# A change to a kernel

A Trainium2 kernel in raw Bass. Each change is traced through the code before it is run; then its result is given, and at the end why.

## The inputs

From the reference program:

~~~python
D_MODEL = 1024
BATCH = 1
SEQ = 256
DEPTH = 1
D_MIX = D_MODEL
RWKV_WIDTH = D_MIX // 2
RWKV_HEAD_DIM = 64
RWKV_HEADS = RWKV_WIDTH // RWKV_HEAD_DIM
DECAY_LORA = 64
ICLR_LORA = 64
GATE_LORA = 128
GLA_V_WIDTH = D_MIX - RWKV_WIDTH
GLA_HEADS = 4
GLA_DV = GLA_V_WIDTH // GLA_HEADS
GLA_DK = GLA_DV // 2
GLA_K_WIDTH = GLA_HEADS * GLA_DK
GLA_GATE_LORA = 16
GLA_TAU = 16.0
GLA_CHUNK = 16
N_GROUPS = 4
EXPERTS_PER_GROUP = 8
N_EXPERTS = N_GROUPS * EXPERTS_PER_GROUP
TOP_K = 2
D_EXPERT = 512
MOE_BLOCK = 128
RMS_EPS = 1e-6
RWKV_GN_EPS = 64e-5
RWKV_SPLITS = (RWKV_WIDTH, RWKV_WIDTH, RWKV_WIDTH, DECAY_LORA, DECAY_LORA, ICLR_LORA, ICLR_LORA, GATE_LORA)
GLA_SPLITS = (GLA_K_WIDTH, GLA_K_WIDTH, GLA_V_WIDTH, GLA_GATE_LORA, GLA_GATE_LORA, GLA_V_WIDTH)
RWKV_COLS = sum(RWKV_SPLITS)
D_IN_PROJ = RWKV_COLS + sum(GLA_SPLITS)
DEPTH_2 = 2
N_EVEN = (DEPTH_2 + 1) // 2
N_ODD = DEPTH_2 // 2
Q_BLOCK = 128
EPS = 1e-6
SB_HEADS = 8
SB_HEAD_DIM = 64
MLA_HEADS = 8
def setup_inputs(seed=0):
    out = dict(first_inputs(seed))
    for name, value in second_inputs(seed + 1).items():
        if name != "x":
            out[name + "_2"] = value
    return out
def setup_inputs(seed=0):
    import zlib
    import numpy as np
    out = dict(_drawn_inputs(seed))
    spreads = {}
    factors = {'rw_ln_b': 4.122,
     'moe_b_coarse': 3.5,
     'moe_b_fine': 3.016,
     'att_q_latent_norm_2': 5.425,
     'att_kv_latent_norm_2': 3.754,
     'att_q_norm_2': 3.385,
     'att_k_norm_2': 4.162,
     'ssm_norm_2': 42.958,
     'ssm_a_re_2': 200.0,
     'dffn_norm_2': 5.68,
     'moe_norm_2': 4.348,
     'ssm_a_im_2': 2.9,
     'ssm_log_dt_2': 2.913,
     'ssm_b_re_2': 2.863,
     'ssm_b_im_2': 3.255,
     'ssm_c_re_2': 2.995,
     'ssm_c_im_2': 2.827}
    for name, (base, spread) in spreads.items():
        noise = np.random.default_rng([zlib.crc32(name.encode()), seed]).standard_normal(out[name].shape)
        drawn = base * np.exp(spread * noise) if base else spread * noise
        out[name] = jnp.asarray(drawn.astype(out[name].dtype))
    for name, factor in factors.items():
        out[name] = (out[name] * factor).astype(out[name].dtype)
    return out
~~~

## The kernel

This version passes the check below. Parts that the changes do not touch are left out, as marked.

~~~python
from contextlib import ExitStack
import numpy as np
import concourse.bass as bass
from concourse import mybir
F32 = mybir.dt.float32
ALU = mybir.AluOpType
ACT = mybir.ActivationFunctionType
AXX = mybir.AxisListType.X
P = 128
T = 256
TT = T // P
D = 1024
KT = D // P
# ... lines 14 to 16 left out
NH = 8
# ... lines 18 to 35 left out
FC = 512
NFC = F2 // FC
# ... lines 38 to 56 left out
    same = (r // CH) == (c // CH)
# ... lines 58 to 92 left out
        self.banks, self.filled, self.emptied = banks, filled, emptied
        self.at, n = {}, 0
# ... lines 95 to 100 left out
    def claim(self, pe, n):
        if n >= 4:
            pe.wait_ge(self.emptied, n - 3)
        return self.banks[n % 4]
    def take(self, eng, n):
        eng.wait_ge(self.filled, n + 1)
        return self.banks[n % 4]
    def landed(self, eng, n):
        eng.wait_ge(self.emptied, n + 1)
# ... lines 110 to 116 left out
    def settle(self):
        if self.n:
            self.eng.wait_ge(self.sem, self.n)
def block_kernel(nc, a, out):
    ctx = ExitStack()
    with ctx:
        def sb(name, shape, dt=F32, stack=None):
            return (stack or ctx).enter_context(nc.sbuf_tensor(name, shape, dt))
# ... lines 125 to 130 left out
        xn = sb("xn", [P, TT, D])
        hT = sb("hT", [P, KT, T])
        st = sb("st", [P, 96])
        slot = [sb(f"slot{i}", [P, KT, FC]) for i in range(3)]
        def pcol(name, i=0, n=1):
            o = PAR[name][0] + i
            return par[:, o:o + n]
# ... lines 138 to 176 left out
        Vt = hT[:, 0:4, :].rearrange("p a b -> p (a b)").rearrange("p (t w) -> p t w", t=TT)
        kds = hT[:, 4:8, :]
        Yr = xn[:, :, 0:W]
# ... lines 180 to 197 left out
        S = sb("S", [P, NCH, 4, HD], stack=rw)
# ... lines 199 to 207 left out
        qh = xn[:, :, 0:NH * MQK].rearrange("p t (h c) -> p t h c", h=NH)
# ... lines 209 to 213 left out
        sqr = sb("sqr", [P, NH * MQK], stack=att)
        stt = sb("stt", [P, 8, NH], stack=att)
        za = wq_up[:, :, :].rearrange("p a b -> p (a b)").rearrange("p (a b) -> p a b", a=3)
        lf = wkv_up[:, 0:2 * T].rearrange("p (a b) -> p a b", a=2)
        wT = wkv_up[:, 2 * T:4 * T].rearrange("p (a b) -> p a b", a=2)
# ... lines 219 to 234 stand in the diff
        ffn = ExitStack()
        sg = sb("sg", [P, 2, T], stack=ffn)
        hact = sb("hact", [P, 2, 4, T], stack=ffn)
        wr = sb("wr", [P, KT, 48], stack=ffn)
        lg = sb("lg", [P, TT, 36], stack=ffn)
        lm = sb("lm", [P, TT, 32], stack=ffn)
        top = sb("top", [P, TT, 8], stack=ffn)
        wexp = sb("wexp", [P, TT, N_E1], stack=ffn)
        msk = sb("msk", [P, TT, N_E1], stack=ffn)
        rank = sb("rank", [P, TT, N_E1], stack=ffn)
        cnt = sb("cnt", [P, 2], stack=ffn)
        over = sb("over", [P, 1], mybir.dt.int32, stack=ffn)
        sel = sb("sel", [P, 2, TT, CAP], stack=ffn)
        selT = sb("selT", [CAP, T], stack=ffn)
        xgT = sb("xgT", [P, 2, KT, CAP], stack=ffn)
        sgx = sb("sgx", [CAP, FC], stack=ffn)
        hsb = sb("hsb", [CAP, FC], stack=ffn)
        hTs = sb("hTs", [P, 4, CAP], stack=ffn)
        yacc = sb("yacc", [CAP, D], stack=ffn)
        ffn.close()
# ... lines 255 to 258 left out
        ssm_in = sem("ssm_in")
        router_in = sem("router_in")
        slot_in = [sem(f"slot_in{i}") for i in range(6)]
        v_filled, v_emptied = sem("v_filled"), sem("v_emptied")
# ... lines 263 to 277 left out
        mixed = sem("mixed")
# ... lines 279 to 297 left out
        s5_arg = sem("s5_arg")
        s5_val = sem("s5_val")
        s5_mat = sem("s5_mat")
        s5_h = sem("s5_h")
# ... lines 302 to 306 left out
        inv_items = 4 + 4 + 2 + (NLEV - 1) * 2 + (NLEV - 2) * 2 + (NLEV - 1) * 2 + 4
        V = Ring(psum[0:4], v_filled, v_emptied, [
            ("ln1", 4), ("gl_z", 2)]
            + [(f"gl{d}_{n}", c) for d in range(DIRS) for n, c in (("q", 2), ("h", 2), ("y", 2))]
            + [("rw_p", 8), ("kk", 2)]
# ... lines 312 to 318 stand in the diff
            ("vt", 2)]
            + [(f"rw{d}_{n}", c) for d in range(DIRS) for n, c in (("lora", 4), ("t0", 8), ("t1", 8))]
            + [("sqk", 4), ("sv", 2), ("lat", 2), ("headsT", 8)]
            + [(f"st{h}", 1) for h in range(HP)]
            + [(f"ml{h}", c) for h in range(HP) for c in (3,)]
            + [("ffn", 4 * NFC), ("glu", 4)])
        class Experts:
# ... lines 326 to 339 left out
            def items(self, first, last):
                out = []
                for c in range(self.nfc):
                    out += [f"gate{c}"] + [f"hT{c}"] * (not (first and c == 0)) + [f"up{c}"]
# ... lines 344 to 363 left out
        for n, i in (("g0", 0), ("g1", 1), ("g2", 2), ("g3", 0), ("r0", 1), ("r1", 2), ("r2", 0), ("r3", 1),
# ... lines 365 to 371 left out
        for u in range(NFC):
# ... lines 373 to 378 left out
        moe2 = Experts("moe2", N_E2, NFC, N_E1 + NFC, moe2_use, S_.at["glu"] + 3)
        def either(eng, x, dense, gathered):
            eng.wait_ge(route_known, 1 if x is moe1 else 2)
            flag = eng.value_load(over[0:1, 0:1], min_val=0, max_val=1)
            with eng.If(flag > 0):
# ... lines 384 to 389 stand in the diff
            return slot[i]
        win = a["w_in"][0].rearrange("(t p) n -> p t n", p=P)
        ROOTS = ["ln1", "gla", "kk", "gn", "ln2", "lnf", "att", "lat", "heads", "dffn", "ssm", "moe"]
        NORMS = ["ln1", "ln2", "att", "dffn", "ssm", "moe"]
        block = ctx.enter_context(nc.Block())
        @block.sync
        def _(sp):
            def load(name, src, ring=None, item=None):
                if isinstance(ring, Ring):
                    sp.wait_ge(ring.filled, item + 1)
                elif ring is not None:
                    sp.wait_ge(ring, item)
                i, n = loads[name]
                sp.dma_start(slot[i][:, 0:src.shape[1], 0:src.shape[2]], src).then_inc(slot_in[i], 16)
            sp.dma_start(x_sb[:], a["x"][0].rearrange("(t p) d -> p t d", p=P)).then_inc(x_in, 16)
            sp.dma_start(par[:], a["par"]).then_inc(misc_in, 16)
            sp.dma_start(con[:], a["con"]).then_inc(misc_in, 16)
            load("g0", win[:, :, GL_Q:GL_Q + 512])
            load("g1", win[:, :, GL_V:GL_V + 512])
            load("g2", win[:, :, GL_GATE:GL_GATE + 32])
            sp.dma_start(rows[:], a["rows"].partition_broadcast(P)).then_inc(misc_in, 16)
            sp.dma_start(gw2[:], a["gw2"]).then_inc(misc_in, 16)
# ... lines 412 to 415 left out
            sp.wait_ge(mixed, 1)
            sp.dma_start(w2[:], a["w2"]).then_inc(lora_in, 16)
            sp.dma_start(a2[:], a["a2"]).then_inc(lora_in, 16)
            sp.dma_start(g2[:], a["rw_g2"][0]).then_inc(lora_in, 16)
# ... lines 420 to 423 left out
            def unit(parity, gate, up, down, vwait, swait):
                s = 3 * parity
                if vwait is not None:
                    sp.wait_ge(gu_read, vwait)
                sp.dma_start(slot[s][:], gate.rearrange("(t p) n -> p t n", p=P)).then_inc(slot_in[s], 16)
                sp.dma_start(slot[s + 1][:], up.rearrange("(t p) n -> p t n", p=P)).then_inc(slot_in[s + 1], 16)
                if swait is not None:
                    sp.wait_ge(down_read, swait)
                sp.dma_start(slot[s + 2][:].rearrange("p a b -> p (a b)").rearrange("p (t n) -> p t n", t=4),
                             down.rearrange("(t p) n -> p t n", p=P)).then_inc(slot_in[s + 2], 16)
            g1, u1, d1 = a["moe_w_gate"][0], a["moe_w_up"][0], a["moe_w_down"][0]
            sp.wait_ge(mixed, 2)
            sp.wait_ge(v_filled, V.at["wout"] + 4)
            sp.dma_start(wr[:, :, 0:36], a["wr1"].rearrange("(t p) n -> p t n", p=P)).then_inc(router_in, 16)
            unit(0, g1[0], u1[0], d1[0], None, None)
            unit(1, g1[1], u1[1], d1[1], None, None)
            with sp.Fori(1, N_E1 // 2) as i:
# ... lines 441 to 454 left out
            sp.wait_ge(mixed, 3)
            sp.dma_start(wq_up[:], a["att_w_q_up_2"][0].rearrange("(t p) n -> p t n", p=P)).then_inc(up_in, 16)
            sp.dma_start(wkv_up[:], a["att_w_kv_up_2"][0]).then_inc(up_in, 16)
            fg, fu, fd = a["dffn_w_gate_2"][0], a["dffn_w_up_2"][0], a["dffn_w_down_2"][0]
            for u in range(NFC):
                c = slice(u * FC, u * FC + FC)
                if u == 0:
                    vw, sw = None, None
                    sp.wait_ge(s_filled, S_.at["sv"] + 2)
# ... lines 464 to 475 stand in the diff
                i, _ = loads[n]
                sp.wait_ge(down_read, N_E1 + NFC - 1)
                sp.dma_start(slot[i][:].rearrange("p a b -> p (a b)").rearrange("p (t n) -> p t n", t=4),
                             glu[:, :, k * D:k * D + D]).then_inc(slot_in[i], 16)
            g2_, u2_, d2_ = a["moe_w_gate_2"][0], a["moe_w_up_2"][0], a["moe_w_down_2"][0]
            unit(0, g2_[0][:, 0:FC], u2_[0][:, 0:FC], d2_[0][0:FC, :], N_E1 + NFC, N_E1 + NFC)
            sp.wait_ge(v_emptied, V.at["glu"] + 4)
            sp.wait_ge(s_filled, S_.at["glu"] + 4)
            unit(1, g2_[0][:, FC:2 * FC], u2_[0][:, FC:2 * FC], d2_[0][FC:2 * FC, :], None, None)
            sp.dma_start(wr[:, :, 0:8], a["moe_router_2"][0].rearrange("(t p) n -> p t n", p=P)).then_inc(router_in, 16)
            with sp.Fori(1, N_E2 * NFC // 2) as i:
                for s in range(2):
                    n = 2 * i + s
                    e, c = n // NFC, (n % NFC) * FC
                    unit(s, g2_[bass.ds(e, 1), :, bass.ds(c, FC)].rearrange("o k n -> (o k) n"),
                         u2_[bass.ds(e, 1), :, bass.ds(c, FC)].rearrange("o k n -> (o k) n"),
                         d2_[bass.ds(e, 1), bass.ds(c, FC), :].rearrange("o k n -> (o k) n"),
                         N_E1 + NFC + n - 1, N_E1 + NFC + n - 1)
            sp.wait_ge(out_ready, 1)
            sp.dma_start(out[0].rearrange("(t p) d -> p t d", p=P), x_sb[:]).then_inc(out_done, 16)
            sp.wait_ge(out_done, 16)
        @block.tensor
        def _(pe):
            def mm(o, l, r, start=True, stop=True):
                return nc.tensor.matmul(o, l, r, start=start, stop=stop)
            def turn(n):
                for j in range(4):
                    b = V.claim(pe, n + j)
                    for k in range(2):
                        for t in range(TT):
                            c = (2 * j + k) * P
                            last = nc.tensor.transpose(b[:, k * T + t * P:k * T + t * P + P],
                                                       xn[:, t, c:c + P], ident)
                    last.then_inc(V.filled, 1)
            def project_T(o, w, c, width=P):
                for k in range(KT):
                    last = mm(o, w[:, k, c:c + width], hT[:, k, :], k == 0, k == KT - 1)
                return last
            def project(o, w, t, c, n):
                for k in range(KT):
                    last = mm(o, hT[:, k, t * P:t * P + P], w[:, k, c:c + n], k == 0, k == KT - 1)
# ... lines 517 to 521 left out
            w = arrived(pe, "g0")
# ... lines 523 to 607 left out
            for d in range(DIRS):
                order = list(range(NCH))[::1 - 2 * d]
                lo = 64 * d
# ... lines 611 to 753 left out
            pe.wait_ge(mixed, 2)
# ... lines 755 to 997 left out
            turn(V.at["dffn"])
            V.landed(pe, V.at["dffn"] + 3)
            for u in range(NFC):
                k = [loads[f"f{u}_{j}"][1] for j in range(3)]
                expert(u % 2, k, (V.filled, V.emptied, V.at["ffn"]), (S_.filled, S_.emptied, S_.at["ffn"]),
                       V.at["ffn"] + 4 * u, S_.at["ffn"] + 4 * u)
            pe.wait_ge(normed, 5)
            turn(V.at["ssm"])
            V.landed(pe, V.at["ssm"] + 3)
            w = arrived(pe, "s0")
            for j in range(2):
                b = V.claim(pe, V.at["u"] + j)
                for k in range(2):
                    last = project_T(b[:, k * T:k * T + T], w, (2 * j + k) * P)
# ... lines 1012 to 1029 stand in the diff
            gl = [slot[loads[n][0]][:].rearrange("p a b -> p (a b)").rearrange("p (t n) -> p t n", t=4)
                  for n in ("s1", "s2")]
            for t in range(TT):
                for c in range(2):
                    for r, ring in ((1, S_), (0, V)):
                        b = ring.claim(pe, ring.at["glu"] + 2 * t + c)
                        for k in range(4):
                            last = mm(b[:, :], yT[:, k, t * P:t * P + P], gl[r][:, k, c * 512:c * 512 + 512],
# ... lines 1038 to 1049 left out
        def _(act):
            own = Own(act, act_own)
            def f(o, i, func, bias=0.0, scale=1.0, **k):
                return nc.scalar.activation(o, i, func, bias=bias, scale=scale, **k)
# ... lines 1054 to 1072 left out
            for d in range(DIRS):
# ... lines 1074 to 1076 left out
                own(f(ge[:, d, :], ge[:, d, :], ACT.Exp, scale=-1.0))
                own.settle()
                f(ge[:, d, :], ge[:, d, :], ACT.Ln, bias=1.0).then_inc(gl_val, 1)
            for d in range(DIRS):
# ... lines 1081 to 1084 left out
                f(gP[:, 0, :], flat, ACT.Exp, scale=1 / 16)
                f(gP[:, 1, :], flat, ACT.Exp, scale=-1 / 16)
                f(gP[:, 2, :], gce[:, :, :].rearrange("p a b -> p (a b)"), ACT.Exp, scale=1 / 16)
                f(gPc[:, :], cend, ACT.Exp, scale=1 / 16).then_inc(gl_val, 1)
# ... lines 1089 to 1149 left out
            for t in range(TT):
                f(lg[:, t, 0:4], lg[:, t, 0:4], ACT.Exp, bias=st[:, 10 + t:11 + t], accum_out=st[:, 12 + t:13 + t])
                f(wexp[:, t, :], lm[:, t, :], ACT.Exp, bias=st[:, 14 + t:15 + t])
                f(st[:, 18 + t:19 + t], top[:, t, 1:2], ACT.Exp, bias=st[:, 14 + t:15 + t]).then_inc(logit_exp, 1)
# ... lines 1154 to 1169 left out
            for h in range(NH):
# ... lines 1171 to 1173 left out
                own(f(za[:, 1, :], za[:, 1, :], ACT.Exp, scale=-1.0))
# ... lines 1175 to 1177 left out
                f(za[:, 2, :], za[:, 2, :], ACT.Exp).then_inc(w_exp, 1)
                if h % 2:
                    empty(S_.at[f"st{h // 2}"], (hT[:, h // 2, :], lambda b: b[:, 0:T], 1.0))
            for h in range(NH):
                act.wait_ge(maxed, h + 1)
                for q in range(2):
                    last = f(za[:, 0, q * T:q * T + T], za[:, 1, q * T:q * T + T], ACT.Exp,
                             bias=st[:, 24 + q:25 + q], scale=MQK ** -0.5, accum_out=st[:, 26 + q:27 + q])
                last.then_inc(p_exp, 1)
                s = S_.at[f"ml{h // 2}"]
                empty(s + h % 2, (pTt[:, h % 2, :], lambda b: b[:, 0:3 * P], 1.0))
# ... lines 1189 to 1203 stand in the diff
                for c in range(2):
                    n = 2 * t + c
                    b = S_.take(act, S_.at["glu"] + n)
                    if n:
                        V.landed(act, V.at["glu"] + n - 1)
# ... lines 1209 to 1211 left out
            for t in range(TT):
                f(wexp[:, t, 0:8], lm[:, t, 0:8], ACT.Exp, bias=st[:, 14 + t:15 + t])
                f(st[:, 18 + t:19 + t], top[:, t, 1:2], ACT.Exp, bias=st[:, 14 + t:15 + t]).then_inc(logit_exp, 1)
            either(act, moe2, dense, gathered)
        @block.vector
        def _(dve):
            own = Own(dve, dve_own)
            vec = nc.vector
            def tt(o, x, y, op):
                return vec.tensor_tensor(o, x, y, op)
            def ts(o, x, s1, op0, s2=None, op1=None):
                return vec.tensor_scalar(o, x, s1, s2, op0, op1) if op1 is not None else \
                    vec.tensor_scalar(o, x, s1, None, op0)
            def stt_(o, x, s, y, op0, op1):
                return vec.scalar_tensor_tensor(out=o, in0=x, scalar=s, in1=y, op0=op0, op1=op1)
            def do(ins):
                own(ins)
                own.settle()
            def signal(ins, s, value):
                ins.then_inc(s, 1)
                dve.wait_ge(s, value)
            def flat(x):
                return x.rearrange("p a b -> p (a b)")
            def spread(col, n):
                return col.unsqueeze(2).to_broadcast([col.shape[0], col.shape[1], n])
            def tiled(x, n):
                return x.unsqueeze(1).to_broadcast([x.shape[0], n, x.shape[1]])
            def rooted_(name):
                dve.wait_ge(rooted, ROOTS.index(name) + 1)
            def mean_square(name, i, o, n, eps):
                signal(ts(o, i, 1.0 / n, ALU.mult, eps, ALU.add), meansq, ROOTS.index(name) + 1)
            def norm(name, dst=None):
                own.settle()
                for t in range(TT):
                    own(vec.tensor_tensor_reduce(out=xn[:, t, :], in0=x_sb[:, t, :], in1=x_sb[:, t, :], scale=1.0,
# ... lines 1247 to 1250 left out
                do(vec.reciprocal(st[:, 6:8], st[:, 4:6]))
                for t in range(TT):
                    ins = ts((dst or xn)[:, t, :], x_sb[:, t, :], st[:, 6 + t:7 + t], ALU.mult)
# ... lines 1254 to 1288 left out
            for d in range(DIRS):
# ... lines 1290 to 1297 left out
                tt(gce[:, :, :].rearrange("p k (c s) -> p (k c) s", s=CH), spread(by_chunk[:, :, end], CH), by_chunk,
                   ALU.subtract).then_inc(gl_arg, 1)
# ... lines 1300 to 1376 left out
            for j in range(2):
                b = V.take(dve, V.at["kk"] + j)
                ts(sca[:, 2, j * 512:j * 512 + 512], b[:, :], 1e-24, ALU.max).then_inc(V.emptied, 1)
# ... lines 1380 to 1384 left out
            for d in range(DIRS):
# ... lines 1386 to 1421 left out
                for t in range(TT):
                    v = V.at[f"rw{d}_t{t}"]
                    for i, dst in enumerate((LN, MQ)):
                        for j in range(4):
                            b = V.take(dve, v + 4 * i + j)
                            h = 4 * (j % 2) + j // 2
                            tt(dst[:, h:h + 3:2].rearrange("p h a b -> p h (a b)"),
                               b[:, :].rearrange("p (h c) -> p h c", h=2),
                               tiled(cst("mask2", d, 2 * P), 2), ALU.mult).then_inc(V.emptied, 1)
                    for g in range(2):
                        b = V.take(dve, v + 8 + g)
                        tt(L1[:, g:NH:2, :], b[:, :].rearrange("p (h c) -> p h c", h=4),
                           tiled(cst("mask2", 2 * (1 - d), P), 4), ALU.mult).then_inc(V.emptied, 1)
# ... lines 1435 to 1442 left out
                    for l in range(2, NLEV + 1):
                        for g in range(2):
                            b = V.take(dve, n)
                            tt(WM[:, 4 * g:4 * g + 4, :], b[:, :].rearrange("p (h c) -> p h c", h=4),
                               tiled(cst(lev, l - 1, P), 4), ALU.mult).then_inc(V.emptied, 1)
                            n += 1
                        for g in range(2):
                            for dst in ((X, XT) if l < NLEV else (XT,)):
# ... lines 1451 to 1453 left out
                                tt(o, o, b[:, :].rearrange("p (h c) -> p h c", h=4),
                                   ALU.subtract).then_inc(V.emptied, 1)
# ... lines 1456 to 1478 left out
                for e in range(2):
                    b = V.take(dve, V.at[f"rw{d}_y"] + e)
                    for t in range(TT):
                        lo, hi = 0, P
                        if order[0] // 2 == t:
                            lo, hi = (0, 64) if order[0] % 2 else (64, P)
# ... lines 1485 to 1530 left out
            tt(lg[:, :, :], b[:, 0:72].rearrange("p (t c) -> p t c", t=TT), tiled(row("rb"), TT),
               ALU.add).then_inc(V.emptied, 1)
# ... lines 1533 to 1548 left out
            def unit(hid, out_, n, sn, credit, silus, parity, weight):
# ... lines 1550 to 1558 left out
                for t in range(TT):
                    for c in range(2):
# ... lines 1561 to 1563 left out
                        stt_(o, b[:, :], weight(t), o, ALU.mult, ALU.add).then_inc(se, 1)
# ... lines 1565 to 1575 left out
            def gathered(x):
# ... lines 1577 to 1581 left out
                def take(n):
                    dve.wait_ge(x.x_filled, n + 1)
# ... lines 1584 to 1604 left out
                def one(i, k, base, first, last):
# ... lines 1606 to 1611 left out
                    for c in range(x.nfc):
                        dve.wait_ge(x.silu, x.nfc * e + c + 1)
                        dve.sem_inc(x.x_emptied, 1)
                        if f"hT{c}" in at:
                            take(base + at[f"hT{c}"])
                            vec.tensor_copy(hTs[:, :, :].rearrange("p a b -> p (a b)"),
                                            psum[(ph + at[f"hT{c}"]) % 4][:, :]).then_inc(x.x_emptied, 1)
# ... lines 1619 to 1711 left out
            for i, x in enumerate((qh, kh)):
                for t in range(TT):
# ... lines 1714 to 1716 left out
                    co, si = tiled(rope[:, t, 0, :], NH), tiled(rope[:, t, 1, :], NH)
# ... lines 1718 to 1720 left out
                    own(tt(r1, r1, co, ALU.mult))
                    own(tt(r2, r2, co, ALU.mult))
                    own.settle()
                    own(tt(r1, r1, rpv[1], ALU.subtract))
                    do(tt(r2, r2, rpv[0], ALU.add))
            signal(vec.memset(st[:, 92:93], 0.0), heads_ready, 1)
            for h in range(NH):
# ... lines 1728 to 1734 left out
                signal(vec.memset(st[:, 91:92], 0.0), z_ready, h + 1)
# ... lines 1736 to 1738 left out
                do(stt_(lf[:, :, :], z2, 0.0, l2, ALU.max, ALU.add))
# ... lines 1740 to 1742 left out
                signal(tt(lf[:, 1, P:T], lf[:, 1, P:T], cst("before"), ALU.mult), fails, h + 1)
                do(stt_(za[:, 2, :], za[:, 0, :], 0.0, za[:, 1, :], ALU.min, ALU.subtract))
                b = V.take(dve, n + 1)
                tt(za[:, 2, :], za[:, 2, :], b[:, :], ALU.subtract).then_inc(V.emptied, 1)
                V.landed(dve, n + 1)
                signal(vec.memset(st[:, 91:92], 0.0), w_arg, h + 1)
# ... lines 1749 to 1758 left out
                signal(tt(wT[:, 1, P:T], e2[:, 1, P:T], cst("before"), ALU.mult), w_ready, h + 1)
            dve.wait_ge(S_.filled, S_.at["st3"] + 1)
            for h in range(NH):
                b = V.take(dve, V.at["mla"] + h)
                own(tt(za[:, 1, 0:P], b[:, 0:P], cst("causal"), ALU.add))
                own(ts(za[:, 1, P:T], b[:, P:T], 0.0, ALU.mult, -1e30, ALU.add))
# ... lines 1765 to 1771 left out
                signal(ts(st[:, 24:26], st[:, 22:24], -(MQK ** -0.5), ALU.mult), maxed, h + 1)
                dve.wait_ge(p_exp, h + 1)
                do(vec.reciprocal(st[:, 28:30], st[:, 26:28]))
                own(ts(za[:, 0, 0:T], za[:, 0, 0:T], st[:, 28:29], ALU.mult))
                own.settle()
                signal(ts(za[:, 0, T:2 * T], za[:, 0, T:2 * T], st[:, 29:30], ALU.mult), p_ready, h + 1)
# ... lines 1778 to 1786 stand in the diff
            turned(V.at["ssm"], "ssm")
            for j in range(2):
# ... lines 1789 to 1896 stand in the diff
                    n = 2 * t + c
                    b = V.take(dve, V.at["glu"] + n)
                    S_.landed(dve, S_.at["glu"] + n)
                    o = x_sb[:, t, c * 512:c * 512 + 512]
                    do(tt(gsig2, b[:, :], gsig, ALU.mult))
                    tt(o, o, gsig2, ALU.add).then_inc(V.emptied, 1)
                    V.landed(dve, V.at["glu"] + n)
# ... lines 1904 to 1908 left out
            for t in range(TT):
                do(vec.max(top[:, t, :], lm[:, t, 0:8]))
                do(ts(st[:, 14 + t:15 + t], top[:, t, 0:1], -1.0, ALU.mult))
            signal(vec.memset(st[:, 92:93], 0.0), logit_max, 2)
            dve.wait_ge(logit_exp, 4)
            do(ts(st[:, 18:20], st[:, 18:20], 1.0, ALU.add))
            do(vec.reciprocal(st[:, 20:22], st[:, 18:20]))
# ... lines 1916 to 1923 left out
def layout(x):
    col = lambda v: v.reshape(-1, P).T
    f = np.float32
    par = [x["ln1_w"], x["rw_mu"], x["rw_w0_f"], x["rw_w0_b"], x["rw_a0_f"], x["rw_a0_b"], x["rw_k_k"],
           x["rw_k_a"], x["rw_r_k"], x["gla_gb_f"], x["gla_gb_b"], x["ln2_w"], x["att_norm_2"],
           x["att_q_latent_norm_2"], x["att_kv_latent_norm_2"], x["dffn_norm_2"], x["ssm_norm_2"], x["moe_norm_2"],
           x["ssm_d_2"], x["ssm_a_re_2"], x["ssm_a_im_2"], np.broadcast_to(x["ssm_log_dt_2"][0][:, None], (32, 64))]
    rows = [x["rw_ln_w"], x["rw_ln_b"], x["gla_norm_w"], x["ln_f_w"], x["att_q_norm_2"], x["att_k_norm_2"],
            x["moe_b_coarse"], x["moe_b_fine"]]
    gw2 = np.zeros((32, 2, 256), f)
    gw2[0:16, 0] = x["gla_gw2_f"][0]
    gw2[16:32, 1] = x["gla_gw2_b"][0]
    bT = np.zeros((4, 2, 16, 4, 2, 2, 64), f)
    cT = np.zeros((2, 64, 16, 2, 2, 16), f)
    for r, (b, c) in enumerate((("ssm_b_re_2", "ssm_c_re_2"), ("ssm_b_im_2", "ssm_c_im_2"))):
        bb = x[b][0].reshape(4, 4, 2, 64, 16)
        cc = x[c][0].reshape(16, 2, 16, 64)
        for g in range(2):
            bT[:, g, :, :, r, g, :] = bb[:, :, g].transpose(1, 3, 0, 2)
            cT[g, :, :, r, g, :] = cc[:, g].transpose(2, 0, 1)
    return {
        "par": np.concatenate([col(v) for v in par], 1),
        "rows": np.concatenate([v.reshape(-1) for v in rows]),
        "con": np.concatenate(list(constants().values()), 1),
        "gw2": gw2,
        "w2": np.concatenate([x["rw_w2_f"][0], x["rw_w2_b"][0]], 0),
        "a2": np.concatenate([x["rw_a2_f"][0], x["rw_a2_b"][0]], 0),
        "wr1": np.concatenate([x["moe_w_coarse"][0], x["moe_w_fine"][0]], 1),
        "bT": bT.reshape(P, 4, 2, P),
        "cT": cT.reshape(P, 16, 2, 32),
# ... lines 1954 to 1968 left out
~~~

## The check

Each version is built for the chip and then run in the instruction-level simulator with its race detector on. The run must end, and the outputs must be finite and agree with the reference within bounds. A version can fail by a data race, a semaphore race, a deadlock, NaN or inf, wrong values, a read of memory that it has not written, or a refusal by the build. The simulator fills memory that was never written with NaN and refuses most reads of bytes that still belong to an earlier tile.

## Change 1, to the kernel above

~~~diff
--- before.py
+++ after.py
@@ -219,16 +219,17 @@
         pTt = wkv_up[:, 0:6 * P].rearrange("p (a b) -> p a b", a=2)
         att.close()
         ssm = ExitStack()
+        sb("dense_part", [P, 10, T], stack=ssm)
         uT = sb("uT", [P, 4, T], stack=ssm)
         bT = sb("bT", [P, 4, 2, P], stack=ssm)
         cT = sb("cT", [P, 16, 2, 32], stack=ssm)
         par16 = sb("par16", [P, 24, 16], stack=ssm)
         pi16 = sb("pi16", [P, 16], mybir.dt.int32, stack=ssm)
         rot = sb("rot", [P, 2, 16, T], stack=ssm)
-        rtm = sb("rtm", [P, 2, 16, T // 2], stack=ssm)
         yT = hT[:, 0:4, :]
-        vst = xn[:, 0, :].rearrange("p (a b) -> p a b", a=4)
-        hst = xn[:, 1, 0:2 * T].rearrange("p (a b) -> p a b", a=2)
+        rtm = xn[:, :, :].rearrange("p s (j t) -> p s j t", j=8)
+        vst = xn[:, :, :].rearrange("p s (a b) -> p (s a) b", a=2)
+        hst = hT[:, 4:8, :].rearrange("p (s a) b -> p s (a b)", s=2)
         gsig = xn[:, 1, 512:1024]
         gsig2 = hT[:, 4:6, :].rearrange("p a b -> p (a b)")
         ssm.close()
@@ -312,7 +313,7 @@
             + [(f"rw{d}_{n}", c) for d in range(DIRS) for n, c in (("t0", inv_items), ("t1", inv_items), ("s", 2), ("y", 2))]
             + [("bonus", 1), ("gate", 2), ("mixT", 4), ("wout", 4), ("ln2", 4), ("route1", 1), ("rank1", 1),
                ("att", 4), ("lat", 2), ("q_up", 4), ("kv_up", 4), ("stick", 16), ("mla", 8), ("wout2", 4),
-               ("dffn", 4), ("ffn", 4 * NFC), ("ssm", 4), ("u", 2), ("s5", 32), ("glu", 4),
+               ("dffn", 4), ("ffn", 4 * NFC), ("ssm", 4), ("u", 2), ("s5", 24), ("glu", 4),
                ("moe", 4), ("route2", 1), ("rank2", 1)])
         S_ = Ring(psum[4:8], s_filled, s_emptied, [
             ("gl_qk", 2), ("gl_v", 2), ("gl_g", 1), ("gl_og", 2), ("gl0_kt", 1), ("gl1_kt", 1),
@@ -384,6 +385,8 @@
                 dense(x)
             with eng.Else():
                 gathered(x)
+        def s5_item(kind, i):
+            return V.at["s5"] + (2 * i + max(i - 1, 0) if kind == "in" else (23 if i == 7 else 3 * i + 4))
         def arrived(eng, name):
             i, n = loads[name]
             eng.wait_ge(slot_in[i], 16 * n)
@@ -464,12 +467,11 @@
                 elif u == 1:
                     vw, sw = None, None
                     sp.wait_ge(v_filled, V.at["wout2"] + 4)
+                    sp.dma_start(bT[:], a["bT"]).then_inc(ssm_in, 16)
+                    sp.dma_start(cT[:], a["cT"]).then_inc(ssm_in, 16)
                 else:
                     vw, sw = N_E1 + u - 1, N_E1 + u - 1
                 unit(u % 2, fg[:, c], fu[:, c], fd[c, :], vw, sw)
-            sp.wait_ge(mixed, 4)
-            sp.dma_start(bT[:], a["bT"]).then_inc(ssm_in, 16)
-            sp.dma_start(cT[:], a["cT"]).then_inc(ssm_in, 16)
             load("s0", a["ssm_w_in_2"][0].rearrange("(t p) n -> p t n", p=P), gu_read, N_E1 + NFC - 1)
             glu = a["ssm_w_glu_2"][0].rearrange("(t p) n -> p t n", p=P)
             for n, k in (("s1", 0), ("s2", 1)):
@@ -1012,18 +1014,28 @@
                 last.then_inc(V.filled, 1)
             V.landed(pe, V.at["u"] + 1)
             pe.wait_ge(ssm_in, 32)
-            for j in range(16):
-                o = 32 * (j % 4)
-                b = V.claim(pe, V.at["s5"] + 2 * j)
+            def s5_in(i):
                 for k in range(2):
-                    last = mm(b[:, k * T:k * T + T], bT[o:o + 32, j // 4, k, :], uT[o:o + 32, j // 4, :])
+                    b = V.claim(pe, s5_item("in", i) + k)
+                    for m in range(2):
+                        j = 2 * i + m
+                        o = 32 * (j % 4)
+                        last = mm(b[:, m * T:m * T + T], bT[o:o + 32, j // 4, k, :], uT[o:o + 32, j // 4, :])
+                    last.then_inc(V.filled, 1)
+            s5_in(0)
+            s5_in(1)
+            pe.wait_ge(s5_mat, 1)
+            for i in range(8):
+                pe.wait_ge(s5_h, i + 1)
+                b = V.claim(pe, s5_item("out", i))
+                for m in range(2):
+                    j = 2 * i + m
+                    o = 32 * (j % 4)
+                    mm(b[o:o + 32, 0:T], cT[:, j, 0, :], hst[:, 0, m * T:m * T + T], True, False)
+                    last = mm(b[o:o + 32, 0:T], cT[:, j, 1, :], hst[:, 1, m * T:m * T + T], False, True)
                 last.then_inc(V.filled, 1)
-                if j == 0:
-                    pe.wait_ge(s5_mat, 1)
-                pe.wait_ge(s5_h, j + 1)
-                b = V.claim(pe, V.at["s5"] + 2 * j + 1)
-                mm(b[o:o + 32, 0:T], cT[:, j, 0, :], hst[:, 0, :], True, False)
-                mm(b[o:o + 32, 0:T], cT[:, j, 1, :], hst[:, 1, :], False, True).then_inc(V.filled, 1)
+                if i < 6:
+                    s5_in(i + 2)
             pe.wait_ge(y_gelu, 1)
             for n, name in enumerate(("s2", "s1")):
                 arrived(pe, name)
@@ -1189,15 +1201,16 @@
                 if h % 2:
                     empty(s + 2, (hT[:, 4 + h // 2, :], lambda b: b[:, 0:T], 1.0))
             root("dffn", st[:, 4:6], st[:, 2:4])
+            p16 = lambda i: par16[:, i, :]
+            f(p16(0), pcol("ldt", 0, 16), ACT.Exp).then_inc(s5_val, 1)
             for u in range(NFC):
                 gates(V.at["ffn"], V.at["ffn"] + 4 * u, 0, V.filled, V.emptied, silu_done)
+                if u == 1:
+                    act.wait_ge(s5_arg, 1)
+                    f(p16(3), p16(2), ACT.Exp)
+                    f(p16(5), p16(4), ACT.Sin)
+                    f(p16(7), p16(6), ACT.Sin).then_inc(s5_val, 1)
             root("ssm", st[:, 4:6], st[:, 2:4])
-            p16 = lambda i: par16[:, i, :]
-            f(p16(0), pcol("ldt", 0, 16), ACT.Exp).then_inc(s5_val, 1)
-            act.wait_ge(s5_arg, 1)
-            f(p16(3), p16(2), ACT.Exp)
-            f(p16(5), p16(4), ACT.Sin)
-            f(p16(7), p16(6), ACT.Sin).then_inc(s5_val, 1)
             act.wait_ge(y_sum, 1)
             f(yT[:, :, :], yT[:, :, :], ACT.Gelu_apprx_tanh).then_inc(y_gelu, 1)
             for t in range(TT):
@@ -1778,9 +1791,90 @@
             add_out(V.at["wout2"])
             norm("dffn")
             turned(V.at["dffn"], "dffn")
+            q = lambda i: par16[:, i, :]
+            def s5_arguments():
+                dve.wait_ge(s5_val, 1)
+                do(ts(q(1), pcol("lre", 0, 16), -1e-4, ALU.min))
+                do(tt(q(2), q(1), q(0), ALU.mult))
+                do(tt(q(4), pcol("lim", 0, 16), q(0), ALU.mult))
+                do(ts(q(6), q(4), float(np.pi / 2), ALU.add))
+                magic = 12582912.0
+                pi_hi = float(np.float32(6.28125))
+                pi_lo = float(2 * np.pi - 6.28125)
+                for i in (4, 6):
+                    do(ts(q(8), q(i), float(1 / (2 * np.pi)), ALU.mult, magic, ALU.add))
+                    do(ts(q(8), q(8), magic, ALU.subtract))
+                    do(stt_(q(i), q(8), -pi_hi, q(i), ALU.mult, ALU.add))
+                    do(stt_(q(i), q(8), -pi_lo, q(i), ALU.mult, ALU.add))
+                    do(ts(q(i), q(i), 3.1415925, ALU.min, -3.1415925, ALU.max))
+                signal(vec.memset(st[:, 92:93], 0.0), s5_arg, 1)
+            def s5_coefficients():
+                dve.wait_ge(s5_val, 2)
+                im = pcol("lim", 0, 16)
+                do(tt(q(9), q(3), q(7), ALU.mult))
+                do(ts(q(9), q(9), -1.0, ALU.add))
+                do(tt(q(10), q(3), q(5), ALU.mult))
+                do(tt(q(11), q(1), q(1), ALU.mult))
+                do(tt(q(8), im, im, ALU.mult))
+                do(tt(q(11), q(11), q(8), ALU.add))
+                do(vec.reciprocal(q(11), q(11)))
+                do(tt(q(12), q(9), q(1), ALU.mult))
+                do(tt(q(8), q(10), im, ALU.mult))
+                do(tt(q(12), q(12), q(8), ALU.add))
+                do(tt(q(12), q(12), q(11), ALU.mult))
+                do(tt(q(13), q(10), q(1), ALU.mult))
+                do(tt(q(8), q(9), im, ALU.mult))
+                do(tt(q(13), q(13), q(8), ALU.subtract))
+                do(tt(q(13), q(13), q(11), ALU.mult))
+                dve.wait_ge(ssm_in, 32)
+                cr, ci = spread(q(12), 32), spread(q(13), 32)
+                t0 = vst[:, 0, :].rearrange("p (a b) -> p a b", a=16)
+                t1 = vst[:, 1, :].rearrange("p (a b) -> p a b", a=16)
+                own(tt(t0, cT[:, :, 0, :], ci, ALU.mult))
+                own(tt(t1, cT[:, :, 1, :], ci, ALU.mult))
+                own.settle()
+                own(tt(cT[:, :, 0, :], cT[:, :, 0, :], cr, ALU.mult))
+                own(tt(cT[:, :, 1, :], cT[:, :, 1, :], cr, ALU.mult))
+                own.settle()
+                own(tt(cT[:, :, 0, :], cT[:, :, 0, :], t1, ALU.subtract))
+                do(tt(cT[:, :, 1, :], cT[:, :, 1, :], t0, ALU.add))
+                do(ts(cT[:, :, 1, :], cT[:, :, 1, :], -1.0, ALU.mult))
+                signal(vec.memset(st[:, 92:93], 0.0), s5_mat, 1)
+            def s5_table(n, j0, jn):
+                c, s = spread(q(14)[:, j0:j0 + jn], n), spread(q(15)[:, j0:j0 + jn], n)
+                re, mi = rot[:, 0, j0:j0 + jn, 0:n], rot[:, 1, j0:j0 + jn, 0:n]
+                ra, rb = rot[:, 0, j0:j0 + jn, n:2 * n], rot[:, 1, j0:j0 + jn, n:2 * n]
+                ta, tb = rtm[:, 0, :, 0:n], rtm[:, 1, :, 0:n]
+                own(tt(ta, mi, s, ALU.mult))
+                own(tt(tb, mi, c, ALU.mult))
+                own(tt(ra, re, c, ALU.mult))
+                own(tt(rb, re, s, ALU.mult))
+                own.settle()
+                own(tt(ra, ra, ta, ALU.subtract))
+                do(tt(rb, rb, tb, ALU.add))
+            def s5_tables(lo, hi):
+                if lo == 1:
+                    own(vec.memset(rot[:, 0, :, 0:1], 1.0))
+                    own(vec.memset(rot[:, 1, :, 0:1], 0.0))
+                    own(vec.tensor_copy(q(14), q(7)))
+                    do(vec.tensor_copy(q(15), q(5)))
+                n = lo
+                while n < hi:
+                    for j0 in (0, 8):
+                        s5_table(n, j0, 8)
+                    do(tt(q(16), q(15), q(15), ALU.mult))
+                    do(tt(q(15), q(15), q(14), ALU.mult))
+                    do(ts(q(15), q(15), 2.0, ALU.mult))
+                    do(tt(q(14), q(14), q(14), ALU.mult))
+                    do(tt(q(14), q(14), q(16), ALU.subtract))
+                    n *= 2
+            beside = {0: s5_arguments, 2: s5_coefficients, 3: lambda: s5_tables(1, 32),
+                      4: lambda: s5_tables(32, 128), 5: lambda: s5_tables(128, 256)}
             for u in range(NFC):
                 unit((V.filled, V.emptied, V.at["ffn"], silu_done), (S_.filled, S_.emptied, S_.at["ffn"]),
                      V.at["ffn"] + 4 * u, S_.at["ffn"] + 4 * u, 0, 4 * u, u % 2, lambda t: 1.0)
+                if u in beside:
+                    beside[u]()
             dve.wait_ge(S_.emptied, S_.at["ffn"] + 4 * NFC)
             signal(vec.memset(st[:, 92:93], 0.0), mixed, 4)
             norm("ssm")
@@ -1789,108 +1883,44 @@
                 b = V.take(dve, V.at["u"] + j)
                 vec.tensor_copy(uT[:, 2 * j:2 * j + 2, :].rearrange("p a b -> p (a b)"), b[:, :]).then_inc(V.emptied, 1)
             V.landed(dve, V.at["u"] + 1)
-            q = lambda i: par16[:, i, :]
-            dve.wait_ge(s5_val, 1)
-            do(ts(q(1), pcol("lre", 0, 16), -1e-4, ALU.min))
-            do(tt(q(2), q(1), q(0), ALU.mult))
-            do(tt(q(4), pcol("lim", 0, 16), q(0), ALU.mult))
-            do(ts(q(6), q(4), float(np.pi / 2), ALU.add))
-            magic = 12582912.0
-            pi_hi = float(np.float32(6.28125))
-            pi_lo = float(2 * np.pi - 6.28125)
-            for i in (4, 6):
-                do(ts(q(8), q(i), float(1 / (2 * np.pi)), ALU.mult, magic, ALU.add))
-                do(ts(q(8), q(8), magic, ALU.subtract))
-                do(stt_(q(i), q(8), -pi_hi, q(i), ALU.mult, ALU.add))
-                do(stt_(q(i), q(8), -pi_lo, q(i), ALU.mult, ALU.add))
-                do(ts(q(i), q(i), 3.1415925, ALU.min, -3.1415925, ALU.max))
-            signal(vec.memset(st[:, 92:93], 0.0), s5_arg, 1)
-            dve.wait_ge(s5_val, 2)
-            im = pcol("lim", 0, 16)
-            do(tt(q(9), q(3), q(7), ALU.mult))
-            do(ts(q(9), q(9), -1.0, ALU.add))
-            do(tt(q(10), q(3), q(5), ALU.mult))
-            do(tt(q(11), q(1), q(1), ALU.mult))
-            do(tt(q(8), im, im, ALU.mult))
-            do(tt(q(11), q(11), q(8), ALU.add))
-            do(vec.reciprocal(q(11), q(11)))
-            do(tt(q(12), q(9), q(1), ALU.mult))
-            do(tt(q(8), q(10), im, ALU.mult))
-            do(tt(q(12), q(12), q(8), ALU.add))
-            do(tt(q(12), q(12), q(11), ALU.mult))
-            do(tt(q(13), q(10), q(1), ALU.mult))
-            do(tt(q(8), q(9), im, ALU.mult))
-            do(tt(q(13), q(13), q(8), ALU.subtract))
-            do(tt(q(13), q(13), q(11), ALU.mult))
-            dve.wait_ge(ssm_in, 32)
-            cr, ci = spread(q(12), 32), spread(q(13), 32)
-            t0 = vst[:, 0:2, :].rearrange("p a b -> p (a b)").rearrange("p (a b) -> p a b", a=16)
-            t1 = vst[:, 2:4, :].rearrange("p a b -> p (a b)").rearrange("p (a b) -> p a b", a=16)
-            own(tt(t0, cT[:, :, 0, :], ci, ALU.mult))
-            own(tt(t1, cT[:, :, 1, :], ci, ALU.mult))
-            own.settle()
-            own(tt(cT[:, :, 0, :], cT[:, :, 0, :], cr, ALU.mult))
-            own(tt(cT[:, :, 1, :], cT[:, :, 1, :], cr, ALU.mult))
-            own.settle()
-            own(tt(cT[:, :, 0, :], cT[:, :, 0, :], t1, ALU.subtract))
-            do(tt(cT[:, :, 1, :], cT[:, :, 1, :], t0, ALU.add))
-            do(ts(cT[:, :, 1, :], cT[:, :, 1, :], -1.0, ALU.mult))
-            signal(vec.memset(st[:, 92:93], 0.0), s5_mat, 1)
-            own(vec.memset(rot[:, 0, :, 0:1], 1.0))
-            own(vec.memset(rot[:, 1, :, 0:1], 0.0))
-            own.settle()
-            do(vec.tensor_copy(q(14), q(7)))
-            do(vec.tensor_copy(q(15), q(5)))
-            n = 1
-            while n < T:
-                c, s = spread(q(14), n), spread(q(15), n)
-                re, mi = rot[:, 0, :, 0:n], rot[:, 1, :, 0:n]
-                ra, rb = rot[:, 0, :, n:2 * n], rot[:, 1, :, n:2 * n]
-                own(tt(rtm[:, 0, :, 0:n], mi, s, ALU.mult))
-                own(tt(rtm[:, 1, :, 0:n], mi, c, ALU.mult))
-                own(tt(ra, re, c, ALU.mult))
-                own(tt(rb, re, s, ALU.mult))
-                own.settle()
-                own(tt(ra, ra, rtm[:, 0, :, 0:n], ALU.subtract))
-                own(tt(rb, rb, rtm[:, 1, :, 0:n], ALU.add))
-                do(tt(q(16), q(15), q(15), ALU.mult))
-                do(tt(q(15), q(15), q(14), ALU.mult))
-                do(ts(q(15), q(15), 2.0, ALU.mult))
-                do(tt(q(14), q(14), q(14), ALU.mult))
-                do(tt(q(14), q(14), q(16), ALU.subtract))
-                n *= 2
-            for j in range(16):
-                o = 32 * (j % 4)
-                n = V.at["s5"] + 2 * j
-                b = V.take(dve, n)
-                co, si = rot[:, 0, j, :], rot[:, 1, j, :]
-                v0, v1 = vst[:, 0, :], vst[:, 1, :]
-                own(tt(v0, b[:, 0:T], co, ALU.mult))
-                own(tt(vst[:, 2, :], b[:, T:2 * T], si, ALU.mult))
-                own(tt(v1, b[:, T:2 * T], co, ALU.mult))
-                own.settle()
-                tt(vst[:, 3, :], b[:, 0:T], si, ALU.mult).then_inc(V.emptied, 1)
-                V.landed(dve, n)
-                own(tt(v0, v0, vst[:, 2, :], ALU.add))
-                do(tt(v1, v1, vst[:, 3, :], ALU.subtract))
-                dec = q(3)[:, j:j + 1].to_broadcast([P, T])
-                own(vec.tensor_tensor_scan(vst[:, 2, :], dec, v0, 0.0, ALU.mult, ALU.add))
-                do(vec.tensor_tensor_scan(vst[:, 3, :], dec, v1, 0.0, ALU.mult, ALU.add))
-                g0, g1_ = vst[:, 2, :], vst[:, 3, :]
-                if j:
-                    V.landed(dve, n - 1)
-                own(tt(hst[:, 0, :], g0, co, ALU.mult))
-                own(tt(v0, g1_, si, ALU.mult))
-                own(tt(hst[:, 1, :], g0, si, ALU.mult))
-                own(tt(v1, g1_, co, ALU.mult))
-                own.settle()
-                own(tt(hst[:, 0, :], hst[:, 0, :], v0, ALU.subtract))
-                own.settle()
-                signal(tt(hst[:, 1, :], hst[:, 1, :], v1, ALU.add), s5_h, j + 1)
-                b = V.take(dve, n + 1)
-                stt_(yT[o:o + 32, j // 4, :], uT[o:o + 32, j // 4, :], pcol("sd", j // 4)[o:o + 32, :], b[o:o + 32, 0:T],
-                     ALU.mult, ALU.add).then_inc(V.emptied, 1)
-                V.landed(dve, n + 1)
+            for i in range(9):
+                if i < 8:
+                    co, si = (rot[:, k, 2 * i:2 * i + 2, :].rearrange("p a b -> p (a b)") for k in range(2))
+                    v0, v1, w0, w1 = (vst[:, k, :] for k in range(4))
+                    n = s5_item("in", i)
+                    b = V.take(dve, n)
+                    own(tt(v0, b[:, :], co, ALU.mult))
+                    tt(w1, b[:, :], si, ALU.mult).then_inc(V.emptied, 1)
+                    b = V.take(dve, n + 1)
+                    own(tt(w0, b[:, :], si, ALU.mult))
+                    own.settle()
+                    tt(v1, b[:, :], co, ALU.mult).then_inc(V.emptied, 1)
+                    own(tt(v0, v0, w0, ALU.add))
+                    V.landed(dve, n + 1)
+                    do(tt(v1, v1, w1, ALU.subtract))
+                    for m in range(2):
+                        dec = q(3)[:, 2 * i + m:2 * i + m + 1].to_broadcast([P, T])
+                        c = slice(m * T, m * T + T)
+                        own(vec.tensor_tensor_scan(w0[:, c], dec, v0[:, c], 0.0, ALU.mult, ALU.add))
+                        own(vec.tensor_tensor_scan(w1[:, c], dec, v1[:, c], 0.0, ALU.mult, ALU.add))
+                    own.settle()
+                    if i:
+                        dve.wait_ge(V.filled, s5_item("out", i - 1) + 1)
+                    own(tt(hst[:, 0, :], w0, co, ALU.mult))
+                    own(tt(v0, w1, si, ALU.mult))
+                    own(tt(hst[:, 1, :], w0, si, ALU.mult))
+                    own(tt(v1, w1, co, ALU.mult))
+                    own.settle()
+                    own(tt(hst[:, 0, :], hst[:, 0, :], v0, ALU.subtract))
+                    own(tt(hst[:, 1, :], hst[:, 1, :], v1, ALU.add))
+                    own.settle()
+                    signal(vec.memset(st[:, 92:93], 0.0), s5_h, i + 1)
+                if i:
+                    n, o, j = s5_item("out", i - 1), 64 * ((i - 1) % 2), (i - 1) // 2
+                    b = V.take(dve, n)
+                    stt_(yT[o:o + 64, j, :], uT[o:o + 64, j, :], pcol("sd", j)[o:o + 64, :], b[o:o + 64, 0:T],
+                         ALU.mult, ALU.add).then_inc(V.emptied, 1)
+            V.landed(dve, s5_item("out", 7))
             signal(vec.memset(st[:, 92:93], 0.0), y_sum, 1)
             for t in range(TT):
                 for c in range(2):
~~~

### Trace

1. Hunks in order.
   - Allocation: new `dense_part` [P,10,T] heads the `ssm` stack. `rtm` and `vst` become views of all of `xn`, and `hst` becomes a view of `hT[:,4:8]`.
   - Ring V: "s5" goes from 32 items to 24.
   - New `s5_item`.
   - SP: the `bT`/`cT` loads move to u==1, and `mixed` 4 is no longer awaited.
   - PE: channel blocks j are taken in pairs, with two input banks per pair and one output bank.
   - ACT: `par16` work moves into the dense FFN.
   - DVE: arguments, coefficients and tables run beside dense units 0, 2, 3, 4, 5. The scan loop has nine trips over 512 columns.

2. Does early `ssm` memory hit live dense buffers? `ffn` begins with `sg` (2T) and `hact` (8T), 10T = 2560 words. `dense_part` is 10T. So `uT` starts at word 2560, `bT` at 3584, `cT` at 4608, `par16` at 5632 and `rot` at 6032. The dense pass needs only `sg` and `hact` of that stack. The total is 14224 words against 15760 before, so space shrinks.

3. Do earlier `att` users of those bytes finish first? SP waits `v_filled >= V.at["wout2"] + 4` before `bT` and `cT`. PE reaches wout2 only after the head outputs, which consume `za`, `wT` and `pTt`. ACT writes `p16(0)` after `root("dffn",...)`, which follows the DVE's output addition. Both are ordered.

4. Does dropping `mixed` 4 expose the slots of s0, s1, s2? The slot numbers are left out. The waits are `gu_read`/`down_read` at N_E1+NFC-1. The next `unit(0,...)` waits only for N_E1+NFC, while `unit(1,...)` waits for the glu items. That fits s0 to s2 sitting in slots 3 to 5, with NFC odd, so that the last parity-1 unit is NFC-2 and the count N_E1+NFC-1 covers it. `F2` is not printed; the printed constants agree with each other.

5. Is `xn` free beside the dense units? `turned(V.at["dffn"], ...)` consumed all transposes of it. `vst[:,0,:]` holds 512 = 16*32 words. `rtm` is [P,2,8,128], and `s5_table` takes eight blocks with n up to 128. The ranges 1..32, 32..128, 128..256 fill `rot` fully, and q(14), q(15) persist between calls. Each half table ends in `do`, so reuse of `ta`, `tb` is settled. `norm("ssm")` overwrites `xn` afterwards on the same engine, after `own.settle()`.

6. ACT and DVE cycle? DVE unit 0 needs silu 0, then s5_arg is raised. ACT finishes gates for u=1, waits `s5_arg`, and raises `s5_val` to 2. DVE needs that only after unit 2. `q(2)`, `q(4)`, `q(6)` are settled before the signal. No cycle.

7. Item numbers. in0=0,1; in1=2,3; out0=4; in2=5,6; out1=7; in3=8,9; out2=10; out5=19; in7=20,21; out6=22; out7=23. PE issues in0, in1, out0, in2, out1, ..., in7, out6, out7, the same order. 24 items, and the drop of 8 keeps every later bank modulo 4.

8. Claims and emptying. DVE empties 0,1; then 2,3,4; then 5,6,7. PE out0 claims 4 and needs item 0 emptied, which trip 0 did. Item 7 needs item 3, done in trip 1. Item 9 needs item 5, done in trip 2. Item 22 needs 18 and item 23 needs 19, both emptied by the end of trip 6. DVE trip 7 waits for filled at item 22, which needs only `s5_h` 7. The last trip takes 23. No deadlock.

9. DVE hazards in the loop. `w0` is settled before `v0 += w0`. `V.landed(dve, n + 1)` covers `w1` and `v1` before the subtraction. The scans settle before being read. `hst` is rewritten only after `dve.wait_ge(V.filled, s5_item("out", i - 1) + 1)`, when PE has finished reading it. At i=0, `hT[:,4:8]` was last read by the u projection, whose banks DVE has taken.

10. Output banks. Trip i writes quadrants o and o+32 of one bank: partitions 0..63 for even i, 64..127 for odd. The contraction spans all rows of `cT`, so the two groups are column tiles in different quadrants. The Trainium skill's PSUM page allows column tiles of one bank at once. `stt_` over 64 partitions at 0 or 64 matches, with j//4 = i//2.

11. Input banks. Before, one bank received `bT[o:o+32, j//4, k, :]` for k=0,1 with one o, so both matmuls used the same rows. Now, for a fixed k, one bank `b` receives m=0 with j=2i and m=1 with j=2i+1. For i=0 the operands start at partitions 0 and 32; for i=1 at 64 and 96; for i=7 (j=14,15) at 64 and 96. Each has K=32, so each pair sits in two row tiles. Both write all 128 output partitions of the same bank, columns 0..255 and 256..511.

12. Does anything separate them? Within the m loop there is no wait, and `then_inc` is only on the second. The Trainium skill's TensorE page says matmuls at different row groups run concurrently, starting about 4 ns apart. Its PSUM page says different row tiles may not access one bank at the same time, that software must synchronise, and that two such writes raise PSUM_COLLISION even at disjoint columns. In-order completion does not stop the overlap.

13. The unchanged code respects this. With 64-row heads, `h = 4 * (j % 2) + j // 2` with `dst[:, h:h + 3:2]` puts heads 0,2 / 4,6 / 1,3 / 5,7 into separate banks, and `L1[:, g:NH:2]` also splits by head parity. Those destinations are token-major, so row tile is the apparent reason for the grouping. The new input pairs break that separation.

14. Weighing. Memory reuse, ring counts and the scan loop close. What remains is the bank conflict between m=0 and m=1 in `s5_in(0)`, met at the first pair on every schedule if the checker models row tiles. Whether it does is uncertain. The forecast is a PSUM bank conflict reported as a data race.

Verdict before the run: it fails with a data race (chance of passing: 42 in 100).

### Result

The version failed with a data race.

~~~text
PsumBankConflict: PSUM bank conflict (core 0): PE WRITE(ps1) and the earlier PE WRITE(ps1) both use PSUM bank 1, partitions 0-31, and nothing orders them: the earlier instruction is PE instruction #4002 and engine PE is only synchronized with PE instructions through #4001. PSUM collision: two Tensor Engine matmuls from different row tiles (stationary operands at SBUF partitions 0 and 32, tiling mode 32x128) write the same PSUM bank quadrant (partitions 0-127 and 0-127) without ordering. The PE array runs different row tiles of one tiling mode concurrently; on trn2 this is NRT error 1004 (PSUM_COLLISION) at 4 or more fp32 columns per matmul and silently wrong sums at 1-2 columns.
Prior Instruction I-3880 :  PE Matmult wait:S[v_emptied]>=298 out=[dt.float32@ps1_set:[[512, 128], [1, 256]]] in=[dt.float32@uT_set:[[1024, 32], [1, 256]], dt.float32@bT_set:[[1024, 32], [1, 128]]] start_tensor_calc=True stop_tensor_calc=True tile_size=(32, 128) tile_position=(0, 0) 
Current Instruction I-3881 :  PE Matmult out=[dt.float32@ps1_set+256:[[512, 128], [1, 256]]] in=[dt.float32@uT_set+32768:[[1024, 32], [1, 256]], dt.float32@bT_set+32768:[[1024, 32], [1, 128]]] start_tensor_calc=True stop_tensor_calc=True tile_size=(32, 128) tile_position=(32, 0)  update:S[v_filled]++1
~~~

## Trying a fix

Steps 11 and 12 found this fault: instructions I-3880 and I-3881 are m=0 and m=1 of one `s5_in` pair, at tile positions (0, 0) and (32, 0), both in `ps1`. Each bank must hold one j with both k halves, and DVE must read that layout.

~~~diff
--- before.py
+++ after.py
@@ -1016,10 +1016,10 @@
             pe.wait_ge(ssm_in, 32)
             def s5_in(i):
-                for k in range(2):
-                    b = V.claim(pe, s5_item("in", i) + k)
-                    for m in range(2):
-                        j = 2 * i + m
-                        o = 32 * (j % 4)
-                        last = mm(b[:, m * T:m * T + T], bT[o:o + 32, j // 4, k, :], uT[o:o + 32, j // 4, :])
+                for m in range(2):
+                    b = V.claim(pe, s5_item("in", i) + m)
+                    j = 2 * i + m
+                    o = 32 * (j % 4)
+                    for k in range(2):
+                        last = mm(b[:, k * T:k * T + T], bT[o:o + 32, j // 4, k, :], uT[o:o + 32, j // 4, :])
                     last.then_inc(V.filled, 1)
             s5_in(0)
@@ -1889,14 +1889,14 @@
                     v0, v1, w0, w1 = (vst[:, k, :] for k in range(4))
                     n = s5_item("in", i)
-                    b = V.take(dve, n)
-                    own(tt(v0, b[:, :], co, ALU.mult))
-                    tt(w1, b[:, :], si, ALU.mult).then_inc(V.emptied, 1)
-                    b = V.take(dve, n + 1)
-                    own(tt(w0, b[:, :], si, ALU.mult))
-                    own.settle()
-                    tt(v1, b[:, :], co, ALU.mult).then_inc(V.emptied, 1)
-                    own(tt(v0, v0, w0, ALU.add))
+                    for m in range(2):
+                        c = slice(m * T, m * T + T)
+                        b = V.take(dve, n + m)
+                        parts = b[:, :].rearrange("p (k t) -> p k t", k=2)
+                        own(tt(vst[:, 0:2, c], parts, tiled(co[:, c], 2), ALU.mult))
+                        own.settle()
+                        tt(vst[:, 2:4, c], parts, tiled(si[:, c], 2), ALU.mult).then_inc(V.emptied, 1)
                     V.landed(dve, n + 1)
-                    do(tt(v1, v1, w1, ALU.subtract))
+                    own(tt(v0, v0, w1, ALU.add))
+                    do(tt(v1, v1, w0, ALU.subtract))
                     for m in range(2):
                         dec = q(3)[:, 2 * i + m:2 * i + m + 1].to_broadcast([P, T])
~~~

Both matmuls into a bank now share one row tile, and a bank is reused only after `V.emptied`. The item count stays 24. The new layout puts re*si in `w0` and im*si in `w1`, so the sum and difference take them swapped; both are settled first. The risks are the broadcast operand views and a fault in the slot reuse of s0 to s2, whose numbers are left out. Passing is likely. Chance of passing: 82 in 100.

The patched version passed the check.

The run confirms that the bank conflict is gone and that the swapped `w0` and `w1` agree with the reference; the patched version was not run on a chip. The patch cures the fault and keeps the pairing and the 24 items. "Each bank must hold one j" is too strong: ordering the two row tiles would also do. The `own.settle()` now inside the `m` loop runs twice a trip instead of once, so the first read of each bank is settled before that bank is released, where change 1 did this for the second bank only; no run tested it alone.

## Why change 1 failed

The rule that decides the case is printed in the message and on the Trainium skill's PSUM page: two TensorE matmuls from different row tiles of one tiling mode must not write one PSUM bank quadrant unordered.

Before the change each claimed bank received one `j`, so `k=0` and `k=1` used the same `o` and one row tile. By the skill page and the message a chip would be harmed too, with error 1004.

The trace in hindsight. Steps 11 and 12 decided it, and they hold but for one attribution in step 12.

Step 12 overstates its source with "even at disjoint columns": the PSUM page says that of two different engines, while for row tiles it names one bank and quadrant. The message shows the disjoint-column case, element offsets 0 and 256.

In step 13, that the unchanged code respects the rule is borne out by the first kernel passing the check; that row tiles are the reason for its head grouping rests on left-out matmuls. Steps 3 and 4 also lean on left-out lines (the head outputs, the slot numbers, `NFC`). The patched version passed with those parts of the change in place.

The result settles step 14's doubt: the checker does model row tiles. The item counts in steps 7 and 8 recount correctly, and the patched version keeps them.

To carry over. When matmuls with fewer than 128 contraction rows are regrouped into shared PSUM banks, list the start partition of each stationary operand per bank: unordered writes from different row tiles of one tiling mode to one bank quadrant collide, even in separate columns.
